# A change to a kernel

A Trainium2 kernel in raw Bass. Each change is traced through the code before it is run; then its result is given, and at the end why.

## The inputs

From the reference program:

~~~python
D_MODEL = 1024
BATCH = 1
SEQ = 1024
DEPTH = 2
DEC_BATCH = 8
DEC_SEQ = 1
PAST_LEN = 2048
PAGE_SIZE = 128
A_HEADS = 4
A_DK = 128
A_DV = 128
HGRN_CHUNK = 64
B_HEADS = 8
B_KV_HEADS = 2
B_GROUP = B_HEADS // B_KV_HEADS
B_HD = 64
L_CMP = 32
D_CMP = 16
CMP_HID = 64
L_SLC = 64
N_SEL = 16
WINDOW = 512
Q_BLOCK = 128
SEL_FORCE = 1e9
CONV_DIM = D_MODEL
CONV_W = 3
D_FF = 2816
EPS = 1e-6
N_A = (DEPTH + 1) // 2
N_C = DEPTH // 2
AB_MIX = A_HEADS * A_DV + B_HEADS * B_HD
KV_W = 2 * B_KV_HEADS * B_HD
AB_SPLIT = (A_HEADS * A_DK, A_HEADS * A_DK, A_HEADS * A_DV, A_HEADS * A_DV,
            B_HEADS * B_HD, KV_W, KV_W, KV_W, 3 * B_HEADS)
AB_IN = sum(AB_SPLIT)
kernel_name = 'hgrn2_nsa_shortconv_convffn_step'
_drawn_inputs = setup_inputs
def setup_inputs(seed: int = 0) -> dict:
    key = jax.random.key(seed)
    ks = iter(jax.random.split(key, 32))
    def nrm(shape, scale):
        return jax.random.normal(next(ks), shape, jnp.float32) * scale
    def gain(shape):
        return 1.0 + nrm(shape, 0.05)
    n_pages = PAST_LEN // PAGE_SIZE
    n_used = DEC_BATCH * n_pages
    n_pool = (5 * n_used + 3) // 4
    wb = min(WINDOW, PAST_LEN)
    page_table = jax.random.permutation(next(ks), n_pool)[:n_used].reshape(DEC_BATCH, n_pages).astype(jnp.int32)
    return {
        'x_prompt': nrm((BATCH, SEQ, D_MODEL), 1.0),
        'x_sample': nrm((DEC_BATCH, DEC_SEQ, D_MODEL), 1.0),
        'cache_cmp_kv': nrm((n_pool, PAGE_SIZE, N_A, 2, B_KV_HEADS, B_HD), 1.0),
        'cache_slc_kv': nrm((n_pool, PAGE_SIZE, N_A, 2, B_KV_HEADS, B_HD), 1.0),
        'state_win_kv': nrm((N_A, DEC_BATCH, wb, 2, B_KV_HEADS, B_HD), 1.0),
        'state_hgrn': nrm((N_A, DEC_BATCH, A_HEADS, A_DK, A_DV), 0.5),
        'state_sconv': nrm((N_C, DEC_BATCH, CONV_W - 1, CONV_DIM), 1.0),
        'state_ffn': nrm((DEPTH, DEC_BATCH, CONV_W - 1, 2 * D_FF), 1.0),
        'page_table': page_table,
        'norm_mix': gain((DEPTH, D_MODEL)),
        'norm_ffn': gain((DEPTH, D_MODEL)),
        'norm_final': gain((D_MODEL,)),
        'ab_w_in': nrm((N_A, D_MODEL, AB_IN), D_MODEL ** -0.5),
        'ab_w_out': nrm((N_A, AB_MIX, D_MODEL), AB_MIX ** -0.5),
        'hgrn_lb_logits': nrm((N_A + 1, A_HEADS * A_DK), 0.5),
        'hgrn_norm': gain((N_A, A_HEADS * A_DV)),
        'cmp_pe': nrm((N_A, 2, L_CMP, B_HD), 0.5),
        'cmp_w1': nrm((N_A, 2, L_CMP * B_HD, CMP_HID), (L_CMP * B_HD) ** -0.5),
        'cmp_w2': nrm((N_A, 2, CMP_HID, B_HD), CMP_HID ** -0.5),
        'c_w_in': nrm((N_C, D_MODEL, 3 * CONV_DIM), D_MODEL ** -0.5),
        'c_conv': nrm((N_C, CONV_W, CONV_DIM), CONV_W ** -0.5),
        'c_w_out': nrm((N_C, CONV_DIM, D_MODEL), CONV_DIM ** -0.5),
        'ffn_up': nrm((DEPTH, D_MODEL, 2 * D_FF), D_MODEL ** -0.5),
        'ffn_conv': nrm((DEPTH, CONV_W, 2 * D_FF), CONV_W ** -0.5),
        'ffn_down': nrm((DEPTH, D_FF, D_MODEL), D_FF ** -0.5),
    }
def setup_inputs(seed=0):
    import zlib
    import numpy as np
    out = dict(_drawn_inputs(seed))
    spreads = {}
    factors = {}
    for name, (base, spread) in spreads.items():
        noise = np.random.default_rng([zlib.crc32(name.encode()), seed]).standard_normal(out[name].shape)
        drawn = base * np.exp(spread * noise) if base else spread * noise
        out[name] = __import__('jax').numpy.asarray(drawn.astype(out[name].dtype))
    for name, factor in factors.items():
        out[name] = (out[name] * factor).astype(out[name].dtype)
    return out
~~~

## The kernel

This version passes the check below. Parts that the changes do not touch are left out, as marked.

~~~python
from contextlib import ExitStack, contextmanager
import numpy as np
import concourse.bass as bass
from concourse import mybir
F32 = mybir.dt.float32
F16 = mybir.dt.float16
I32 = mybir.dt.int32
ALU = mybir.AluOpType
ACT = mybir.ActivationFunctionType
AX_X = mybir.AxisListType.X
ds = bass.ds
P = 128
D = 1024
KD = D // P
T = 1024
NB = 8
TT = T + NB
NC = T // P
# ... lines 19 to 23 left out
HA = 4
LEV = 7
# ... lines 26 to 41 left out
class Chain:
    def __init__(self, engine, sem):
        self.engine, self.sem, self.base, self.k = engine, sem, 0, 0
# ... lines 45 to 49 left out
    def link(self, instruction):
        self.up(instruction)
        self.settle()
    @contextmanager
    def turns(self, count, per):
        start = self.base + self.k
        with self.engine.Fori(0, count) as i:
            self.base, self.k = i * per + start, 0
            yield i
            assert self.k == per, f"the body raises {self.k} times, not {per}"
        self.base, self.k = start + count * per, 0
def at(i, per, first):
    return first if i is None else i * per + first
HEAD_TILES = 5
HEAD_PS = HEAD_TILES + 1 + 1 + NC + 1
PLAN = {}
PLAN_N = {}
def plan():
    u, w = 2, 0
    for name, tiles, chunks in (
        ("norm0", 1, 0), ("heads", HA * HEAD_PS, HA * HEAD_TILES), ("kv", 12, 6), ("gates", 1, 0),
# ... lines 71 to 83 left out
def program(nc, x, wk8, wdn, small, cst, hmask, s_hgrn, wgate, pages, cmp_t, slc_kt, slc_v, win_kt, win_v, state_win,
            w1, w2, pe_t, csn, bias_w, bias_s, tri, table, table_c, s_ff, w_ff, s_sc, w_sc,
            o_y, o_hgrn_p, o_hgrn_s, o_cmp_p, o_slc_p, o_win_p, o_cmp_s, o_slc_s, o_win_s, o_sc, o_ff):
    with ExitStack() as ctx:
        def sb(name, shape, dt=F32):
            return ctx.enter_context(nc.sbuf_tensor(name, shape, dt))
        def sem(name):
            return ctx.enter_context(nc.semaphore(name))
# ... lines 92 to 94 left out
        R = sb("R", [P, 31900])
        sm = sb("sm", [P, NORMS * KD + 12])
        lb = sb("lb", [P, 5, HA])
# ... lines 98 to 100 left out
        PS = ctx.enter_context(nc.psum_tensor("PS", [P, 8, 512], F32))
# ... lines 102 to 118 left out
        QE = reg(o + 8200, T)
        KE = reg(o + 9224, T)
        VH = reg(o + 10248, NC + 2, P)
        AM = reg(o + 11528, 2, (LEV + 1) * P)
        AT = reg(o + 13576, 2, P)
        KN = reg(o + 13832, 2, P)
        OT = reg(o + 14088, TT)
        S = reg(o + 15120, P)
        EE = reg(o + 15248, NC)
        VMs = reg(o + 11528, NB, P)[0:NB]
        WG = sb("WG", [P, KD, 3 * HB])
        HM = sb("HM", [P, LEV + 1, P])
        KVT = reg(8256, 4, TT)
        VSL, VWN = reg(12384, NC, P), reg(13408, NC, P)
        SNT = reg(14432, 6, P)
        GT = reg(15200, NC + 1, 3 * HB)
# ... lines 135 to 161 left out
        HF = HM[:, :, :].rearrange("p a b -> p (a b)")
# ... lines 163 to 166 left out
        TAB, TABC = reg(15416, T + 640), reg(17080, NC, 64)
# ... lines 168 to 171 left out
        U = [reg(WK + n * WKW, WKW) for n in range(2)]
        Y = [reg(WK + (2 + n) * WKW, TT) for n in range(2)]
        o = WK + 4 * WKW
        FS = reg(o, 2 * KF, 2, NB)
        FW = reg(o + 704, 2 * KF, 3)
        FO = reg(o + 836, 2 * KF, 2 * (NB + 1))
        CSS = reg(o + 1628, KD, 2, NB)
        CSW = reg(o + 1756, KD, 3)
        CO = reg(o + 1780, KD, 2 * (NB + 1))
        SQ = [reg(WK + n * WKW + 2, TT) for n in range(2)]
        FWD = reg(31668, 2 * KF)
        def halves(v):
            return v.bitcast(F16)
        H2 = halves(hT[:, :, :].rearrange("p a b -> p (a b)")).rearrange("p (k s n) -> p k s n", s=2, n=TT)
        Z2 = halves(reg(0, KF * TT)).rearrange("p (k s n) -> p k s n", s=2, n=TT)
        W2H = halves(reg(28852, 2 * WCH)).rearrange("p (w s n) -> p w s n", w=2, s=2)
        HN = reg(0, KD, TT)
        ACC, RS = reg(WK + 2 * WKW, TT), reg(WK + 3 * WKW, TT)
        x_in = [sem(f"x_in{k}") for k in range(KD)]
        c_in = sem("c_in")
        w_in = [sem(f"w_in{n}") for n in range(2)]
        ps_full = sem("ps_full")
        ps_free = [sem(f"ps_free{n}") for n in range(2)]
        sq_here = sem("sq_here")
        acc_here = sem("acc_here")
        h_here = sem("h_here")
        lb_exp = sem("lb_exp")
        lb_sum = sem("lb_sum")
        f_here = sem("f_here")
        k_here = sem("k_here")
        la_here = sem("la_here")
        a_here = sem("a_here")
        diff_here = sem("diff_here")
        exp_here = sem("exp_here")
        g_here = sem("g_here")
        sl_in = sem("sl_in")
        vm_here = sem("vm_here")
        sn_here = sem("sn_here")
        so_here = sem("so_here")
# ... lines 211 to 216 stand in the diff
        s_out = sem("s_out")
        half_used = sem("half_used")
        nat_out = sem("nat_out")
        snat_out = sem("snat_out")
        w1_zero = sem("w1_zero")
        w1_in = sem("w1_in")
        xc_in = [sem(f"xc_in{n}") for n in range(2)]
        xc_sw = [sem(f"xc_sw{n}") for n in range(2)]
        vec_in = sem("vec_in")
        win_in = sem("win_in")
        bias_in = sem("bias_in")
        tri_in = sem("tri_in")
        qb_zero = sem("qb_zero")
        qb_here = sem("qb_here")
        sx_max = sem("sx_max")
        sx_exp = sem("sx_exp")
        pc_here = sem("pc_here")
        kb_in = [sem(f"kb_in{n}") for n in range(2)]
        kb_sw = [sem(f"kb_sw{n}") for n in range(2)]
        kb_used = sem("kb_used")
        vb_in = [sem(f"vb_in{n}") for n in range(2)]
        vb_sw = [sem(f"vb_sw{n}") for n in range(2)]
        vb_used = sem("vb_used")
        rank_done = sem("rank_done")
        sp_here = sem("sp_here")
        win_copied = sem("win_copied")
        tab_in = sem("tab_in")
        sc_full = sem("sc_full")
        sc_free = sem("sc_free")
        mx_here = sem("mx_here")
        ex_here = sem("ex_here")
        rg_here = sem("rg_here")
        t_full = sem("t_full")
        t_free = sem("t_free")
        pv_full = sem("pv_full")
        pv_free = sem("pv_free")
        ob_here = sem("ob_here")
        rd_here = sem("rd_here")
        pw_here = sem("pw_here")
# ... lines 256 to 283 left out
        def bank(u):
            return PS[:, 3 * (u % 2):3 * (u % 2) + 3, :]
        def wide(u):
            return bank(u)[:, :, 0:TW]
# ... lines 288 to 291 left out
        def wait_free(e, u, i=None, per=0):
            e.wait_ge(ps_free[u % 2], at(i, per // 2, u // 2))
        def wait_emptied(e, u, i=None, per=0):
            wait_free(e, u + 2, i, per)
# ... lines 296 to 298 left out
        HP2, HT2 = 2 * HEAD_PS, 2 * HEAD_TILES
# ... lines 300 to 306 left out
        groups = [-(-(i + 1 + min(i + 1, 5) + 1) // 4) for i in range(NC)]
        def blocks(i):
            wide_ones = ([("slc", t, (NC - 1 - i + t) * P) for t in range(i + 1)]
                         + [("win", t, T + (4 - i + t) * P) for t in range(max(0, i - 4), i + 1)])
            return wide_ones[:1] + [("cmp", 0, T + 640)] + wide_ones[1:]
        units = [(i, j, half) for i in range(NC) for j in range(HA) for half in range(2)]
# ... lines 313 to 322 left out
        def spans(i):
            return ((1, slice((NC - 1 - i) * P, T)), (2, slice(T + (4 - min(i, 4)) * P, T + 640)),
# ... lines 325 to 345 left out
        def samples(engine, load, part, signals, turns=(0, NB // 2)):
            with engine.Fori(0, turns[1] - turns[0]) as i:
                for b in range(2):
                    load(engine, part, signals, i + turns[0], b)
# ... lines 350 to 354 left out
        def split_high(act, c, i=None, per=0, width=D):
            n = c % 2
            act.wait_ge(w_in[n], at(i, 8 * per, 16 * ((W_M + c) // 2 + 1)))
            act.activation(W2H[:, n, 0, 0:width], W[:, n, 0:width], ACT.Copy, scale=UNIT).then_inc(wh_here, 1)
# ... lines 359 to 364 left out
        def _(sp):
# ... lines 366 to 369 left out
            sp.dma_start(HM[:, :, :], hmask).then_inc(c_in, 16)
# ... lines 371 to 374 left out
            with sp.Fori(0, HA // 2) as i:
                for hh in range(2):
                    for k in range(HEAD_TILES):
                        w = W_H + hh * HEAD_TILES + k
                        wait_full(sp, U_H + hh * HEAD_PS + k, i, HP2)
# ... lines 380 to 386 left out
            sp.wait_ge(s_out, 16 * (HA + 1))
# ... lines 388 to 394 left out
            sp.wait_ge(mix_here, HA)
# ... lines 396 to 468 left out
            sp.wait_ge(s_out, 16 * 5)
        @block.gpsimd
        def _(pool):
            pool.memset(eps[:, 0:1], EPS).then_inc(ps_free[0], 1)
            pool.memset(eps[:, 1:2], 0.0).then_inc(ps_free[1], 1)
            pool.memset(eps[:, 2:3], 0.0).then_inc(acc_here, 2)
            pool.memset(eps[:, 3:4], 0.0).then_inc(sn_out, 16)
            pool.memset(eps[:, 4:5], 0.0).then_inc(s_out, 16)
# ... lines 477 to 481 left out
            with pool.Fori(0, HA // 2) as i:
                for hh in range(2):
# ... lines 484 to 489 left out
                    wait_emptied(pool, u + 1, i, HP2)
# ... lines 491 to 497 left out
                    pool.wait_ge(s_here, at(i, 2 * (NC + 1), hh * (NC + 1) + 1))
                    pool.tensor_tensor(QE, QE, QT[:, 0:T], ALU.mult)
# ... lines 500 to 503 left out
            pool.wait_ge(mix_here, HA)
            pool.wait_ge(s_out, 16 * (HA + 1))
# ... lines 506 to 516 left out
            for k in range(HA):
# ... lines 518 to 560 left out
        @block.scalar
        def _(act):
            act.wait_ge(lb_sum, 1)
            act.activation(lb[:, 1:3, :], lb[:, 1:3, :], ACT.Exp).then_inc(lb_exp, 1)
            for k in range(KD):
                act.wait_ge(x_in[k], 16)
                act.wait_ge(acc_here, k + 1)
                act.activation(SQ[k % 2], xT[:, k, :], ACT.Square).then_inc(sq_here, 1)
            wait_full(act, U_N0)
            act.activation(three(RS), wide(U_N0), ACT.Sqrt, bias=eps[:, 0:1]).then_inc(ps_free[U_N0 % 2], 1)
            with act.Fori(0, HA // 2) as i:
                for hh in range(2):
                    u = U_H + hh * HEAD_PS
                    h = i * 2 + hh
                    wait_full(act, u, i, HP2)
                    act.activation(three(FT), wide(u), ACT.Sigmoid).then_inc(ps_free[u % 2], 1)
                    act.wait_ge(f_here, at(i, 2, hh + 1))
                    act.activation(AL, FT, ACT.Ln).then_inc(la_here, 1)
                    wait_full(act, u + 1, i, HP2)
                    act.activation(three(QT), wide(u + 1), ACT.Copy).then_inc(ps_free[(u + 1) % 2], 1)
                    act.wait_ge(a_here, at(i, 2 * NC, (hh + 1) * NC))
                    act.activation(QE, AL[:, 0:T], ACT.Exp).then_inc(exp_here, 1)
                    for lev in range(LEV):
                        act.wait_ge(diff_here, at(i, 2 * (LEV + 1), hh * (LEV + 1) + lev + 1))
                        act.activation(G[:, lev, :], G[:, lev, :], ACT.Exp).then_inc(exp_here, 1)
                    act.wait_ge(diff_here, at(i, 2 * (LEV + 1), (hh + 1) * (LEV + 1)))
                    act.activation(KE, KE, ACT.Exp).then_inc(exp_here, 1)
                    wait_full(act, u + 2, i, HP2)
                    act.activation(three(VT), wide(u + 2), ACT.Copy).then_inc(ps_free[u % 2], 1)
                    wait_full(act, u + 3, i, HP2)
                    act.activation(three(mix[:, ds(h, 1), :].rearrange("p a n -> p (a n)")), wide(u + 3), ACT.Sigmoid
                                   ).then_inc(ps_free[(u + 1) % 2], 1)
                    wait_full(act, u + 4, i, HP2)
                    act.activation(three(mix[:, ds(h + HA, 1), :].rearrange("p a n -> p (a n)")), wide(u + 4), ACT.Copy,
                                   scale=HD ** -0.5).then_inc(ps_free[u % 2], 1)
                    wait_full(act, u + 5, i, HP2)
                    v = bank(u + 5)
                    for n in range(2):
                        act.activation(VH[:, 4 * n:4 * n + 4, :], v[:, n, :].rearrange("p (a b) -> p a b", b=P), ACT.Copy)
                    act.activation(VH[0:NB, NC:NC + 2, :], v[0:NB, 2, 0:2 * P].rearrange("p (a b) -> p a b", b=P),
# ... lines 601 to 609 stand in the diff
                    act.activation(G[:, 2, :], bank(u + 15)[:, 0:2, :].rearrange("p a b -> p (a b)"), ACT.Sqrt, bias=eps[:, 0:1])
                    act.activation(G[:, 3, 0:NB], bank(u + 15)[:, 2, 0:NB], ACT.Sqrt,
                                   bias=eps[:, 0:1]).then_inc(ps_free[(u + 1) % 2], 1)
            act.wait_ge(sn_out, 16 * (HA + 1))
            kv_out = (o_cmp_p[:, 0], o_cmp_p[:, 1], o_slc_p[:, 0], o_slc_p[:, 1], o_win_p[:, 0], o_win_p[:, 1])
            kv_out_s = (o_cmp_s[:, 0], o_cmp_s[:, 1], o_slc_s[:, 0], o_slc_s[:, 1], o_win_s[:, WIN - 1, 0],
                        o_win_s[:, WIN - 1, 1])
            held = (KVT[:, 0, :], KVT[:, 1, :], KVT[:, 2, :], VX, KVT[:, 3, :], VX)
            turned = (NAT[:, 0], NAT[:, 1], NAT[:, 2], VSL.rearrange("p a b -> p (a b)"), NAT[:, 3],
                      VWN.rearrange("p a b -> p (a b)"))
            def hold(n):
                wait_full(act, kv_tile[n])
                act.activation(three(held[n]), wide(kv_tile[n]), ACT.Copy).then_inc(ps_free[kv_tile[n] % 2], 1)
            def turn(n):
                u = kv_turn[n]
                wait_full(act, u)
                act.activation(turned[n], bank(u)[:, 0:2, :].rearrange("p a b -> p (a b)"), ACT.Copy)
                act.activation(SNT[0:NB, n, :], bank(u)[0:NB, 2, 0:P], ACT.Copy).then_inc(ps_free[u % 2], 1)
                wait_emptied(act, u)
                rows = turned[n].rearrange("p (c d) -> p c d", d=P)
                if n >= 4:
                    rows = rows[:, NC - WIN // P:]
                act.dma_start(kv_out[n].rearrange("(c p) d -> p c d", p=P), rows).then_inc(nat_out, 16)
                act.dma_start(kv_out_s[n], SNT[0:NB, n, :]).then_inc(snat_out, 16)
            hold(0)
            act.wait_ge(mix_here, HA)
            for n in range(1, 6):
                hold(n)
                turn(n - 1)
            turn(5)
            wait_full(act, U_G)
            act.activation(GT[:, 0:NC, :].rearrange("p a b -> p (a b)"), bank(U_G)[:, 0, 0:NC * 24], ACT.Sigmoid)
            act.activation(GT[0:NB, NC, :], bank(U_G)[0:NB, 0, NC * 24:(NC + 1) * 24], ACT.Sigmoid
                           ).then_inc(ps_free[U_G % 2], 1)
            def squeeze(n, u, i, per, cols):
                hid = bank(u)
                wait_full(act, u, i, per)
                if i is None:
                    act.activation(PB, hid[:, 2, 0:2], ACT.Copy).then_inc(pb_here, 1)
                    act.wait_ge(pb_here, 1)
                act.activation(HID[:, 0, 0:cols], hid[:, 0, 0:cols], ACT.Silu, bias=PB[:, 0:1])
                act.activation(HID[:, 1, 0:cols], hid[:, 1, 0:cols], ACT.Silu, bias=PB[:, 1:2]).then_inc(ps_free[u % 2], 1)
                wait_full(act, u + 1, i, per)
                kv = bank(u + 1)
                act.activation(KC[:, ds(n, 1), 0:cols], kv[:, 0:1, 0:cols], ACT.Copy)
                act.activation(VC[0:cols, ds(n, 1), :], kv[0:cols, 1:2, 0:P], ACT.Copy).then_inc(ps_free[(u + 1) % 2], 1)
# ... lines 656 to 687 left out
            def heads_out(pair):
                i, j = pair // HA, pair % HA
                act.wait_ge(pv_full, 2 * pair + 2)
                act.activation(mix[:, HA + j, i * P:(i + 1) * P], PS[:, 6 + pair % 2, 0:P], ACT.Copy).then_inc(pv_free, 1)
            def second(n, i, j, half):
                for g in range(groups[i]):
                    m = len(blocks(i)[4 * g:4 * g + 4])
                    act.wait_ge(t_full, group_at[n] + g + 1)
                    act.activation(PT[:, half, 4 * g * P:(4 * g + m) * P], PS[:, 4 + (group_at[n] + g) % 2, 0:m * P], ACT.Copy
# ... lines 697 to 704 left out
            act.wait_ge(pv_free, HA * NC)
            for k in range(HA, 2 * HA):
                act.activation(H2[:, k, 0, :], mix[:, k, :], ACT.Copy).then_inc(mix_hb, 1)
# ... lines 708 to 710 left out
            def after_norm(norm):
                u = PLAN[f"norm{norm}"][0]
                wait_full(act, u)
                act.activation(three(RS), wide(u), ACT.Sqrt, bias=eps[:, 0:1]).then_inc(ps_free[u % 2], 1)
                if norm < 4:
                    for k in range(KD):
                        act.wait_ge(t_here, KD * (norm - 1) + k + 1)
                        act.activation(H2[:, k, 0, :], HN[:, k, :], ACT.Copy).then_inc(hi_here, 1)
# ... lines 719 to 744 left out
            def ffn_up(name, tiles, pairs):
                u, c = PLAN[name][0], STEP[name]
                def turn(i, widths):
                    for p in range(2):
                        for n in range(2):
# ... lines 750 to 755 left out
                            act.activation(three(U[n][:, 2:2 + TT]), wide(t), ACT.Copy, scale=1 / UNIT).then_inc(u_here, 1)
                            act.activation(three(Y[n]), wide(t), ACT.Copy, scale=FWD[:, ds(i * 4 + k, 1)]
                                           ).then_inc(ps_free[t % 2], 1)
# ... lines 759 to 761 left out
                        act.activation(Z2[:, ds(i * 2 + p, 1), 0, :], Y[0].unsqueeze(1), ACT.Copy).then_inc(zhi_here, 1)
# ... lines 763 to 765 left out
            def last_tap(n, sent):
                act.wait_ge(up_in, 16 * sent)
                act.activation(FWD, FW[:, :, 2], ACT.Copy, scale=1 / UNIT).then_inc(fwd_here, 1)
# ... lines 769 to 772 left out
            down_squares("down0", 2, 2 * KF, 0)
            u, c = PLAN["conv_in"][0], STEP["conv_in"]
            with act.Fori(0, KD // 2) as i:
                for n in range(2):
                    v = u + 3 * n
                    wait_full(act, v, i, 6)
                    split_high(act, c + 3 * n + 2, i, 6)
                    act.wait_ge(u_here, at(i, 2, 2 * KF + n))
                    act.activation(three(Y[0]), wide(v), ACT.Copy, scale=1 / UNIT).then_inc(ps_free[v % 2], 1)
                    wait_full(act, v + 1, i, 6)
                    split_high(act, c + 3 * n + 3, i, 6)
                    wait_full(act, v + 2, i, 6)
                    split_high(act, c + 3 * n + 4, i, 6)
                    wait_emptied(act, v + 2, i, 6)
                    act.activation(Z2[:, ds(i * 2 + n, 1), 0, :], Y[1].unsqueeze(1), ACT.Copy).then_inc(cy_hi, 1)
            stage_squares("conv_out", 3, 2 * KF + KD)
            last_tap(2, 6)
            ffn_up("up1", 2 * KF + KD, KF)
            down_squares("down1", 4, 4 * KF + KD, KD, last=True)
        @block.vector
        def _(dve):
            own = Chain(dve, dve_done)
            dve.memset(ACC, 0.0).then_inc(dve_done, 1)
            own.k += 1
            dve.wait_ge(c_in, 16 * 5)
            lg = sm[:, NORMS * KD:NORMS * KD + 8].rearrange("p (a h) -> p a h", a=2)
            own.link(dve.tensor_tensor(lb[:, 0, :], lg[:, 0, :], lg[:, 1, :], ALU.max))
            dve.tensor_tensor(lb[:, 1, :], lg[:, 0, :], lb[:, 0, :], ALU.subtract)
            dve.tensor_tensor(lb[:, 2, :], lg[:, 1, :], lb[:, 0, :], ALU.subtract).then_inc(lb_sum, 1)
            dve.wait_ge(lb_exp, 1)
            own.link(dve.tensor_tensor(lb[:, 0, :], lb[:, 1, :], lb[:, 2, :], ALU.add))
            own.link(dve.reciprocal(lb[:, 0, :], lb[:, 0, :]))
            own.link(dve.tensor_tensor(lb[:, 3, :], lb[:, 1, :], lb[:, 0, :], ALU.mult))
            own.link(dve.tensor_scalar(lb[:, 4, :], lb[:, 3, :], -1.0, 1.0, ALU.mult, ALU.add))
            for k in range(KD):
                dve.wait_ge(sq_here, k + 1)
                dve.wait_ge(acc_here, k + 2)
                dve.tensor_tensor(ACC, ACC, SQ[k % 2], ALU.add).then_inc(acc_here, 1)
            wait_emptied(dve, U_N0)
            own.link(dve.reciprocal(RS, RS))
# ... lines 813 to 819 stand in the diff
                    wait_emptied(dve, u, i, HP2)
                    dve.tensor_scalar(FT, FT, lb[:, 4, ds(h, 1)], lb[:, 3, ds(h, 1)], ALU.mult, ALU.add
                                      ).then_inc(f_here, 1)
                    dve.wait_ge(la_here, at(i, 2, hh + 1))
                    for c in range(NC):
                        a = AL[:, c * P:(c + 1) * P]
                        dve.tensor_tensor_scan(a, ones, a, 0.0, ALU.mult, ALU.add).then_inc(a_here, 1)
                    dve.wait_ge(a_here, at(i, 2 * NC, (hh + 1) * NC))
                    for lev in range(LEV):
                        m = 1 << lev
                        a = AL[:, 0:T].rearrange("p (n t m) -> p n t m", t=2, m=m)
                        g = G[:, lev, :].rearrange("p (n t m) -> p n t m", t=2, m=m)
                        mid = a[:, :, 0, m - 1:m].to_broadcast([P, T // (2 * m), m])
                        dve.tensor_tensor(g[:, :, 0, :], mid, a[:, :, 0, :], ALU.subtract)
                        dve.tensor_tensor(g[:, :, 1, :], a[:, :, 1, :], mid, ALU.subtract).then_inc(diff_here, 1)
                    a = AL[:, 0:T].rearrange("p (n m) -> p n m", m=P)
                    dve.tensor_tensor(KE.rearrange("p (n m) -> p n m", m=P), a[:, :, P - 1:P].to_broadcast([P, NC, P]),
                                      a, ALU.subtract).then_inc(diff_here, 1)
                    dve.wait_ge(exp_here, at(i, 2 * (LEV + 2), hh * (LEV + 2) + 1))
                    dve.tensor_copy(EE.unsqueeze(2), QE.rearrange("p (n m) -> p n m", m=P)[:, :, P - 1:P]
                                    ).then_inc(s_here, 1)
                    wait_emptied(dve, u + 5, i, HP2)
                    dve.tensor_tensor(VMs, VH[0:NB, NC:NC + 1, :].to_broadcast([NB, NB, P]),
                                      ident[0:NB, 0:NB].unsqueeze(2).to_broadcast([NB, NB, P]), ALU.mult
                                      ).then_inc(vm_here, 1)
                    wait_full(dve, u + 6, i, HP2)
                    dve.wait_ge(sl_in, at(i, 32, 16 * (hh + 1)))
                    dve.wait_ge(sn_out, at(i, 32, 16 * (hh + 1)))
                    ps = bank(u + 6)
                    for b in range(NB):
                        ins = dve.scalar_tensor_tensor(SN[:, b, :], SL[:, b, :], FT[:, T + b:T + b + 1],
                                                       ps[:, b // 4, (b % 4) * P:(b % 4 + 1) * P], ALU.mult, ALU.add)
# ... lines 852 to 875 stand in the diff
                    gain = sm[:, ds(h + (NORMS * KD + 8), 1)]
                    own.up(dve.scalar_tensor_tensor(OT[:, 0:T], OT[:, 0:T], gain, G[:, 2, :], ALU.mult, ALU.mult))
                    own.link(dve.scalar_tensor_tensor(OT[:, T:TT], OT[:, T:TT], gain, G[:, 3, 0:NB], ALU.mult, ALU.mult))
                    m = mix[:, ds(h, 1), :].rearrange("p a n -> p (a n)")
                    dve.tensor_tensor(m, m, OT, ALU.mult).then_inc(mix_here, 1)
            dve.wait_ge(w1_in, 16 * 6)
            for k in range(2):
                own.up(dve.tensor_scalar(PEB[:, k, :], W1[:, k, 0, :], PE_T[:, k, 0:1], None, ALU.mult))
            for r in range(1, CMP):
                own.settle()
                for k in range(2):
                    ins = dve.scalar_tensor_tensor(PEB[:, k, :], W1[:, k, r, :], PE_T[:, k, r:r + 1], PEB[:, k, :],
                                                   ALU.mult, ALU.add)
                    if r < CMP - 1:
                        own.up(ins)
                    else:
                        ins.then_inc(peb_here, 1)
            wait_full(dve, U_S - 1)
            dve.wait_ge(qb_zero, 1)
            qf = QB.rearrange("p b c -> p (b c)")
            for half in range(2):
                rows = slice(64 * half, 64 * half + 64)
                for j in range(HA):
                    ins = dve.tensor_copy(qf[rows, j + 4 * half:j + 4 * half + 72 * (NB - 1) + 1:72],
                                          mix[rows, HA + j, T:TT])
            ins.then_inc(qb_here, 1)
            wait_full(dve, U_S)
            ps = bank(U_S)
            dve.tensor_tensor(G24, ps[0:64, 1, 0:24], H24, ALU.mult)
            dve.tensor_tensor(PC[:, 0:NCS], ps[0:64, 0, 0:NCS], BC, ALU.add).then_inc(ps_free[U_S % 2], 1)
            wait_emptied(dve, U_S)
            own.link(dve.tensor_reduce(GS, G24.rearrange("p (h c) -> p c h", c=3), AX_X, ALU.add))
            dve.tensor_reduce(NM[:, 0:1], PC[:, 0:NCS], AX_X, ALU.max, negate=True).then_inc(sx_max, 1)
            wait_full(dve, U_S + 1)
            ps = bank(U_S + 1)
            dve.wait_ge(vec_in, 32)
            dve.tensor_tensor(SW[:, 0:WIN], ps[0:64, 0, :], BW[:, 0:WIN], ALU.add)
            dve.tensor_tensor(SW[:, WIN:WIN + 1], ps[0:64, 1, 0:1], BW[:, WIN:WIN + 1], ALU.add
                              ).then_inc(ps_free[(U_S + 1) % 2], 1)
            wait_emptied(dve, U_S + 1)
            dve.tensor_reduce(NM[:, 2:3], SW, AX_X, ALU.max, negate=True).then_inc(sx_max, 1)
            dve.wait_ge(sx_exp, 1)
            own.link(dve.reciprocal(RI[:, 0:1], DS[:, 0:1]))
# ... lines 919 to 922 left out
            dve.tensor_copy(IT[0:NCS], bank(U_S + 2)[0:NCS, 0, 0:64]).then_inc(ps_free[U_S % 2], 1)
            dve.wait_ge(sx_exp, 2)
            own.link(dve.reciprocal(RI[:, 2:3], DS[:, 2:3]))
            dve.tensor_scalar(SW, SW, RI[:, 2:3], GS[:, 2:3], ALU.mult, ALU.mult).then_inc(sw_here, 1)
            wait_full(dve, U_S + 3)
            ps = bank(U_S + 3)
            dve.tensor_copy(SCO, ps[0:64, 0, 0:NBLK])
            dve.tensor_copy(PCT[0:NCS], ps[0:NCS, 1, 0:64]).then_inc(ps_free[(U_S + 3) % 2], 1)
            wait_emptied(dve, U_S + 3)
            own.link(dve.memset(SCO[:, 0:1], 1e9))
            own.link(dve.memset(SCO[:, NBLK - 2:NBLK], 1e9))
# ... lines 934 to 937 left out
            own.link(dve.tensor_tensor(TB, other, mine, ALU.is_equal))
            own.link(dve.tensor_tensor(TB, TB, TRI, ALU.mult))
            own.link(dve.tensor_tensor(TA, TA, TB, ALU.add))
            own.link(dve.tensor_reduce(RANK, TA, AX_X, ALU.add))
# ... lines 942 to 945 left out
            own.link(dve.tensor_tensor(sb3, sb3, SELB[:, 0:NBLK - 1].unsqueeze(2).to_broadcast([64, NBLK - 1, 64]), ALU.add))
            wait_full(dve, U_S + 5)
            d, e = bank(U_S + 4), bank(U_S + 5)
            flat = "p a b -> p (a b)"
            dve.tensor_tensor(SX[:, PAST:PAST + 1], d[0:64, 2, 0:1], SB[:, PAST:PAST + 1], ALU.add)
            dve.tensor_tensor(SX[:, 0:1024], d[0:64, 0:2, :].rearrange(flat), SB[:, 0:1024], ALU.add
                              ).then_inc(ps_free[U_S % 2], 1)
            dve.tensor_tensor(SX[:, 1024:PAST], e[0:64, 0:2, :].rearrange(flat), SB[:, 1024:PAST], ALU.add
                              ).then_inc(ps_free[(U_S + 1) % 2], 1)
            wait_emptied(dve, U_S + 4)
            wait_emptied(dve, U_S + 5)
            dve.tensor_reduce(NM[:, 1:2], SX, AX_X, ALU.max, negate=True).then_inc(sx_max, 1)
            dve.wait_ge(sx_exp, 3)
            own.link(dve.reciprocal(RI[:, 1:2], DS[:, 1:2]))
            own.link(dve.tensor_scalar(SX, SX, RI[:, 1:2], GS[:, 1:2], ALU.mult, ALU.mult))
# ... lines 961 to 964 left out
            ps = bank(U_S + 6)
            dve.tensor_copy(PTS.rearrange(flat), ps[:, 0:2, :].rearrange(flat))
            dve.tensor_copy(PTW.rearrange(flat), ps[:, 2, 0:256])
            dve.tensor_copy(PN.rearrange(flat), ps[0:NB, 2, 256:384]).then_inc(ps_free[U_S % 2], 1)
            wait_full(dve, U_S + 7)
            own.link(dve.tensor_reduce(OB, bank(U_S + 7)[:, 0, 0:320].rearrange("p (a c) -> p c a", c=64), AX_X, ALU.add))
            ob = OB.rearrange("p (b h) -> p h b", h=HB)
            dve.tensor_copy(mix[0:64, HA:2 * HA, T:TT], ob[0:64, 0:HA, :])
            dve.tensor_copy(mix[64:128, HA:2 * HA, T:TT], ob[64:128, HA:2 * HA, :]).then_inc(ps_free[(U_S + 7) % 2], 1)
# ... lines 974 to 977 left out
            psf = PS[:, :, :].rearrange(flat)
            dve.wait_ge(tab_in, 32)
            def first(n, i, j, half):
# ... lines 981 to 983 left out
                for c, cols in spans(i):
                    tab = TABC[:, i, 0:NCP] if c == 0 else TAB[:, cols]
                    ins = dve.scalar_tensor_tensor(SS[:, n % 3, cols], tab, NSL[:, j + 4 * half:j + 4 * half + 1],
                                                   psf[:, cols], ALU.mult, ALU.add)
                ins.then_inc(sc_free, 1)
                dve.wait_ge(sc_free, n + 1)
                for c, cols in spans(i):
                    ins = dve.tensor_reduce(NG[:, n % 3, c:c + 1], SS[:, n % 3, cols], AX_X, ALU.max, negate=True)
# ... lines 992 to 1018 left out
            dve.wait_ge(mix_a, HA)
            for k in range(HA, 2 * HA):
                dve.wait_ge(mix_hb, k - HA + 1)
                dve.tensor_tensor(H2[:, k, 1, :], mix[:, k, :], H2[:, k, 0, :], ALU.subtract).then_inc(mix_b, 1)
            def add_tile(u, k, n, norm, i):
                wait_full(dve, u + n, i, 2)
                t = xT[:, ds(k, 1), :].rearrange("p a (n m) -> p (a n) m", n=TN)
                dve.scalar_tensor_tensor(t, wide(u + n), 1 / UNIT, t, ALU.mult, ALU.add).then_inc(ps_free[(u + n) % 2], 1)
                dve.wait_ge(sq_here, at(i, 2, KD * norm + n + 1))
                dve.wait_ge(acc_here, at(i, 2, KD * norm + n + 2))
                dve.tensor_tensor(ACC, ACC, SQ[n], ALU.add).then_inc(acc_here, 1)
            def normed(norm):
                wait_emptied(dve, PLAN[f"norm{norm}"][0])
                own.link(dve.reciprocal(RS, RS))
# ... lines 1033 to 1040 left out
            def residual(name, norm):
                u, c = PLAN[name][0], STEP[name]
                own.link(dve.memset(ACC, 0.0))
# ... lines 1044 to 1048 left out
            def down_residual(name, norm, last=False):
                u, c = PLAN[name][0], STEP[name]
                own.link(dve.memset(ACC, 0.0))
# ... lines 1052 to 1061 left out
            def taps(y, row, old, weight, last=None):
                own.up(dve.scalar_tensor_tensor(y[:, 0:T], row[:, 1:1 + T], weight(1), y[:, 0:T], ALU.mult, ALU.add))
                own.link(dve.scalar_tensor_tensor(y[:, T:TT], old(1), weight(1), y[:, T:TT], ALU.mult, ALU.add))
                own.up(dve.scalar_tensor_tensor(y[:, 0:T], row[:, 0:T], weight(0), y[:, 0:T], ALU.mult, ALU.add))
                ins = dve.scalar_tensor_tensor(y[:, T:TT], old(0), weight(0), y[:, T:TT], ALU.mult, ALU.add)
                if last is None:
                    own.link(ins)
                else:
                    ins.then_inc(last, 1)
            def ffn_up(name, tiles, pairs):
# ... lines 1072 to 1083 left out
                with own.turns(KF // 2 - 1, 14) as i:
# ... lines 1085 to 1091 left out
            with own.turns(KD // 2, 8) as i:
                for n in range(2):
# ... lines 1094 to 1104 left out
                    dve.tensor_scalar(Y[1], U[n][:, 2:2 + TT], CSW[:, ds(t, 1), 2], None, ALU.mult
                                      ).then_inc(ps_free[(v + 1) % 2], 1)
# ... lines 1107 to 1111 left out
                    dve.scalar_tensor_tensor(three(Y[1]), wide(v + 2), 1 / UNIT, three(Y[1]), ALU.mult, ALU.mult
                                             ).then_inc(ps_free[v % 2], 1)
# ... lines 1114 to 1119 left out
        def _(pe):
# ... lines 1121 to 1136 left out
                ins.then_inc(ps_full, 1)
            norm(U_N0, 0)
            pe.wait_ge(h_here, KD)
            with pe.Fori(0, HA // 2) as i:
                for hh in range(2):
                    u = U_H + hh * HEAD_PS
                    for k in range(HEAD_TILES):
                        tile(u + k, W_H + hh * HEAD_TILES + k, hT, i, HP2, HT2)
                    wait_free(pe, u + 5, i, HP2)
                    wait_emptied(pe, u + 2, i, HP2)
                    pe.wait_ge(k_here, at(i, 2, hh + 1))
                    ps = bank(u + 5)
                    for c in range(NC):
                        pe.transpose(ps[:, c // 4, (c % 4) * P:(c % 4 + 1) * P], VT[:, c * P:(c + 1) * P], ident)
                    pe.transpose(ps[0:NB, 2, 0:P], VT[:, T:TT], ident)
                    pe.transpose(ps[0:NB, 2, P:2 * P], KT[:, T:TT], ident).then_inc(ps_full, 1)
                    wait_free(pe, u + 6, i, HP2)
                    pe.wait_ge(vm_here, at(i, 2, hh + 1))
                    pss = bank(u + 6)
                    for n in range(2):
                        ins = pe.matmul(pss[:, n, :], VH[0:NB, NC + 1, :], VMs[:, 4 * n:4 * n + 4, :],
                                        start=True, stop=True)
                    ins.then_inc(ps_full, 1)
                    def att(c):
                        uc = u + 7 + c
                        wait_free(pe, uc, i, HP2)
                        ps = bank(uc)
                        tok = slice(c * P, (c + 1) * P)
                        pe.matmul(ps[:, 0, 0:P], KT[:, tok], QT[:, tok], start=True, stop=True)
                        for lev in range(LEV):
                            n = lev + 1
                            pe.matmul(ps[:, n // 4, (n % 4) * P:(n % 4 + 1) * P], G[:, lev, tok], G[:, lev, tok],
                                      start=True, stop=True)
                        pe.transpose(ps[:, 2, 0:P], KE[:, tok], ident).then_inc(ps_full, 1)
                    pe.wait_ge(g_here, at(i, 2 * (LEV + 1), (hh + 1) * (LEV + 1)))
                    att(0)
                    pe.wait_ge(sn_here, at(i, 2, hh + 1))
                    for b in range(NB):
                        ins = pe.matmul(pss[:, 2, b:b + 1], SN[:, b, :], QT[:, T + b:T + b + 1], start=True, stop=True)
                    ins.then_inc(so_here, 1)
# ... lines 1177 to 1190 stand in the diff
                    ps = bank(u + 15)
                    for n in range(2):
                        pe.matmul(ps[:, n, :], mean_v, G[:, 0, n * 512:(n + 1) * 512], start=True, stop=True)
                    pe.matmul(ps[:, 2, 0:NB], mean_v, G[:, 1, 0:NB], start=True, stop=True).then_inc(ps_full, 1)
            held = (KVT[:, 0, :], KVT[:, 1, :], KVT[:, 2, :], VX, KVT[:, 3, :], VX)
            def turn(n):
                u = kv_turn[n]
                wait_free(pe, u)
                wait_emptied(pe, kv_tile[n])
                ps = bank(u)
                for c in range(NC):
                    pe.transpose(ps[:, c // 4, (c % 4) * P:(c % 4 + 1) * P], held[n][:, c * P:(c + 1) * P], ident)
                pe.transpose(ps[0:NB, 2, 0:P], held[n][:, T:TT], ident).then_inc(ps_full, 1)
            tile(kv_tile[0], W_KV, hT)
            for n in range(1, 6):
                tile(kv_tile[n], W_KV + n, hT)
                turn(n - 1)
            turn(5)
            wait_free(pe, U_G)
            for c in range(NC + 1):
                tok = slice(c * P, min((c + 1) * P, TT))
                for k in range(KD):
                    ins = pe.matmul(bank(U_G)[0:min(P, TT - c * P), 0, c * 24:(c + 1) * 24], hT[:, k, tok], WG[:, k, :],
                                    start=(k == 0), stop=(k == KD - 1))
            ins.then_inc(ps_full, 1)
            def squeeze(u, i, per, cols, source):
                wait_free(pe, u, i, per)
                ps = bank(u)
                for k in range(2):
                    for r in range(CMP):
                        ins = pe.matmul(ps[:, k, 0:cols], W1[:, k, r, :], source(k, r), start=(r == 0), stop=(r == CMP - 1))
                if i is None:
                    pe.wait_ge(peb_here, 2)
                    for k in range(2):
                        ins = pe.matmul(ps[:, 2, k:k + 1], PEB[:, k, :], ones[:, 0:1], start=True, stop=True)
                ins.then_inc(ps_full, 1)
                wait_free(pe, u + 1, i, per)
                wait_emptied(pe, u, i, per)
                kv = bank(u + 1)
# ... lines 1230 to 1243 left out
            ps = bank(U_S)
            pe.matmul(ps[0:64, 1, 0:24], B8T, GT[0:NB, NC, :], start=True, stop=True)
# ... lines 1246 to 1250 left out
            ps = bank(U_S + 1)
# ... lines 1252 to 1259 left out
            pe.matmul(bank(U_S + 2)[0:NCS, 0, 0:64], PC[:, 0:NCS], SAME, start=True, stop=True).then_inc(ps_full, 1)
            wait_free(pe, U_S + 3)
            ps = bank(U_S + 3)
# ... lines 1263 to 1268 left out
            d, e = bank(U_S + 4), bank(U_S + 5)
# ... lines 1270 to 1283 left out
            ps = bank(U_S + 6)
# ... lines 1285 to 1294 left out
            ps = bank(U_S + 7)
# ... lines 1296 to 1311 left out
            def first(n, i, j, half):
                rows = slice(64 * half, 64 * half + 64)
                q = mix[rows, HA + j, i * P:(i + 1) * P]
                psf = PS[:, :, :].rearrange("p a b -> p (a b)")
# ... lines 1316 to 1325 left out
            def second(n, i, j, half):
                bl = blocks(i)
                rows = slice(64 * half, 64 * half + 64)
                def values(g):
# ... lines 1330 to 1332 left out
                    for b, (kind, t, _) in enumerate(bl[4 * g:4 * g + 4]):
# ... lines 1334 to 1338 left out
                        ins = pe.matmul(PS[rows, 6 + n // 2 % 2, 0:P], v, p, start=(g == b == 0),
# ... lines 1340 to 1342 left out
                for g in range(groups[i]):
                    if group_at[n] + g >= 2:
                        pe.wait_ge(t_free, group_at[n] + g - 1)
                    for b, (kind, _, c) in enumerate(bl[4 * g:4 * g + 4]):
                        m = NCP if kind == "cmp" else P
                        ins = pe.transpose(PS[0:m, 4 + (group_at[n] + g) % 2, b * P:(b + 1) * P],
# ... lines 1349 to 1356 left out
            pe.wait_ge(pv_free, HA * NC)
# ... lines 1358 to 1391 left out
            stage("mix_out", H2, lambda f: pe.wait_ge(*((mix_a, f + 1) if f < HA else (mix_b, f - HA + 1))))
# ... lines 1393 to 1402 left out
def kernel(**inputs):
# ... lines 1404 to 1414 left out
    pair = [np.concatenate([j * HD + r(HD), (j + HA) * HD + r(HD)]) for j in range(HA)]
    chunks = []
    for h in range(HA):
        chunks += [columns(ab, off + h * P + r(P)) for off in (512, 0, 1024, 1536)] + [columns(ab, 2048 + pair[h])]
    chunks += [columns(ab, 2560 + n * P + r(P)) for n in range(6)]
    mixed = np.concatenate([r(HA * P)] + [HA * P + p for p in pair])
# ... lines 1421 to 1443 left out
    csn[0:64, 0:64] = row[:, None] // HA == row[None] // HA
# ... lines 1445 to 1461 left out
    dist_c = (r(NC) * P)[None, :, None] + r(P)[:, None, None] - (r(64) * STRIDE + CMP - 1)[None, None]
# ... lines 1463 to 1481 left out
    made = {
        "o_y": (P, KD, TT), "o_hgrn_p": (HA, P, P), "o_hgrn_s": (NB, HA, P, P), "o_cmp_p": (T, 2, P), "o_slc_p": (T, 2, P),
# ... lines 1484 to 1510 left out
~~~

## The check

Each version is built for the chip and then run in the instruction-level simulator with its race detector on. The run must end, and the outputs must be finite and agree with the reference within bounds. A version can fail by a data race, a semaphore race, a deadlock, NaN or inf, wrong values, a read of memory that it has not written, or a refusal by the build. The simulator fills memory that was never written with NaN and refuses most reads of bytes that still belong to an earlier tile.

## Change 1, to the kernel above

~~~diff
--- before.py
+++ after.py
@@ -211,6 +211,7 @@
         at_here = sem("at_here")
         oc_here = sem("oc_here")
         s_here = sem("s_here")
+        ot_here = sem("ot_here")
         ot_sq = sem("ot_sq")
         mix_here = sem("mix_here")
         sn_out = sem("sn_out")
@@ -601,9 +602,13 @@
                                    ACT.Copy).then_inc(ps_free[(u + 1) % 2], 1)
                     act.wait_ge(sn_here, at(i, 2, hh + 1))
                     act.dma_start(o_hgrn_s[:, ds(h, 1)].rearrange("b a k v -> k (b a) v"), SN).then_inc(sn_out, 16)
+                    for c in range(NC):
+                        act.wait_ge(oc_here, at(i, 2 * NC, hh * NC + c + 1))
+                        act.activation(OT[:, c * P:(c + 1) * P], PS[:, 6 + c % 2, 0:P], ACT.Copy).then_inc(ot_here, 1)
                     act.wait_ge(s_here, at(i, 2 * (NC + 1), (hh + 1) * (NC + 1)))
                     act.dma_start(o_hgrn_p[ds(h, 1)].rearrange("a k v -> k a v"), S.unsqueeze(1)).then_inc(s_out, 16)
                     wait_emptied(act, u + 14, i, HP2)
+                    act.wait_ge(ot_here, at(i, 2 * NC, (hh + 1) * NC))
                     act.activation(G[:, 0, 0:T], OT[:, 0:T], ACT.Square)
                     act.activation(G[:, 1, 0:NB], OT[:, T:TT], ACT.Square).then_inc(ot_sq, 1)
                     wait_full(act, u + 15, i, HP2)
@@ -813,7 +818,7 @@
             for k in range(KD):
                 dve.scalar_tensor_tensor(hT[:, k, :], xT[:, k, :], sm[:, k:k + 1], RS, ALU.mult, ALU.mult
                                          ).then_inc(h_here, 1)
-            with own.turns(HA // 2, 2 * 11) as i:
+            with own.turns(HA // 2, 2 * 3) as i:
                 for hh in range(2):
                     u = U_H + hh * HEAD_PS
                     h = i * 2 + hh
@@ -852,24 +857,30 @@
                     ins.then_inc(sn_here, 1)
                     dve.wait_ge(so_here, at(i, 2, hh + 1))
                     dve.tensor_copy(OT[:, T:TT], ps[:, 2, 0:NB]).then_inc(ps_free[u % 2], 1)
+                    def state(c):
+                        new = PS[:, 6 + c % 2, P:2 * P]
+                        dve.wait_ge(oc_here, at(i, 2 * NC, hh * NC + c + 1))
+                        if c == 0:
+                            dve.wait_ge(s_out, at(i, 32, 16 * (hh + 1)))
+                            dve.tensor_copy(S, new).then_inc(s_here, 1)
+                        else:
+                            dve.wait_ge(s_here, at(i, 2 * (NC + 1), hh * (NC + 1) + c + 1))
+                            dve.scalar_tensor_tensor(S, S, EE[:, c:c + 1], new, ALU.mult, ALU.add).then_inc(s_here, 1)
                     for c in range(NC):
                         uc = u + 7 + c
                         ps = bank(uc)
                         wait_full(dve, uc, i, HP2)
                         am = AM[:, c % 2, :]
-                        own.link(dve.tensor_tensor(am, ps[:, 0:2, :].rearrange("p a b -> p (a b)"),
-                                                   HM[:, :, :].rearrange("p a b -> p (a b)"), ALU.mult))
-                        dve.tensor_reduce(AT[:, c % 2, :], am.rearrange("p (l t) -> p t l", t=P), AX_X, ALU.add)
-                        dve.tensor_copy(KN[:, c % 2, :], ps[:, 2, 0:P]).then_inc(at_here, 1)
-                        dve.wait_ge(oc_here, at(i, 2 * NC, hh * NC + c + 1))
-                        if c == 0:
-                            dve.wait_ge(s_out, at(i, 32, 16 * (hh + 1)))
-                            dve.tensor_copy(S, ps[:, 2, 2 * P:3 * P]).then_inc(s_here, 1)
-                        else:
-                            dve.wait_ge(s_here, at(i, 2 * (NC + 1), hh * (NC + 1) + c + 1))
-                            dve.scalar_tensor_tensor(S, S, EE[:, c:c + 1], ps[:, 2, 2 * P:3 * P], ALU.mult, ALU.add
-                                                     ).then_inc(s_here, 1)
-                        dve.tensor_copy(OT[:, c * P:(c + 1) * P], ps[:, 2, P:2 * P]).then_inc(ps_free[uc % 2], 1)
+                        dve.tensor_copy(KN[:, c % 2, :], ps[:, 2, 0:P])
+                        dve.tensor_tensor(am, ps[:, 0:2, :].rearrange("p a b -> p (a b)"),
+                                          HM[:, :, :].rearrange("p a b -> p (a b)"), ALU.mult
+                                          ).then_inc(ps_free[uc % 2], 1)
+                        wait_emptied(dve, uc, i, HP2)
+                        dve.tensor_reduce(AT[:, c % 2, :], am.rearrange("p (l t) -> p t l", t=P), AX_X, ALU.add
+                                          ).then_inc(at_here, 1)
+                        if c:
+                            state(c - 1)
+                    state(NC - 1)
                     wait_emptied(dve, u + 15, i, HP2)
                     dve.reciprocal(G[:, 2, :], G[:, 2, :])
                     own.link(dve.reciprocal(G[:, 3, 0:NB], G[:, 3, 0:NB]))
@@ -1177,14 +1188,16 @@
                     for c in range(NC):
                         if c + 1 < NC:
                             att(c + 1)
-                        ps = bank(u + 7 + c)
+                        ps = PS[:, 6 + c % 2, :]
                         tok = slice(c * P, (c + 1) * P)
                         pe.wait_ge(at_here, at(i, 2 * NC, hh * NC + c + 1))
-                        pe.matmul(ps[:, 2, P:2 * P], VH[:, c, :], AT[:, c % 2, :], start=True, stop=(c == 0))
+                        if c >= 2:
+                            pe.wait_ge(ot_here, at(i, 2 * NC, hh * NC + c - 1))
+                        pe.matmul(ps[:, 0:P], VH[:, c, :], AT[:, c % 2, :], start=True, stop=(c == 0))
                         if c:
                             pe.wait_ge(s_here, at(i, 2 * (NC + 1), hh * (NC + 1) + c + 1))
-                            pe.matmul(ps[:, 2, P:2 * P], S, QE[:, tok], start=False, stop=True)
-                        pe.matmul(ps[:, 2, 2 * P:3 * P], KN[:, c % 2, :], VH[:, c, :], start=True, stop=True
+                            pe.matmul(ps[:, 0:P], S, QE[:, tok], start=False, stop=True)
+                        pe.matmul(ps[:, P:2 * P], KN[:, c % 2, :], VH[:, c, :], start=True, stop=True
                                   ).then_inc(oc_here, 1)
                     wait_free(pe, u + 15, i, HP2)
                     pe.wait_ge(ot_sq, at(i, 2, hh + 1))
~~~

### Trace

1. The diff, hunk by hunk.
 - Hunk 1 adds semaphore `ot_here`.
 - Hunk 2 (scalar engine) adds `NC` copies per head from `PS[:, 6 + c % 2, 0:P]` into `OT`, each raising `ot_here`, and a wait on `ot_here` before the squares.
 - Hunk 3 changes the chain count per turn from `2 * 11` to `2 * 3`.
 - Hunk 4 (vector engine) adds `state(c)`, which reads `PS[:, 6 + c % 2, P:2 * P]`, moves the release of `uc` onto the mask multiply, and runs `state` one chunk late.
 - Hunk 5 (tensor engine) moves three matmul outputs from bank 2 of the unit to bank 6 or 7 and adds an `ot_here` wait for `c >= 2`.

2. Chain count. The old head had eight `own.link` calls in the chunk loop plus three afterwards (`link` on `G[:, 3]`, `up`, `link`), which is 11. The eight are gone, so 3 remain per head and 6 per turn. The assertion in `turns` holds.

3. Does each unit still release once? Units u+7 to u+14 were released by the `OT` copy and are now released by the mask multiply, one increment each. The `KN` copy, the other reader of the unit, precedes it on the same strict FIFO queue. `wait_emptied(dve, uc)` asks for `uc // 2 + 1`. With u=3, c=0: uc=10, and the value wanted on `ps_free[0]` is 6. The tensor engine only filled unit 10 after unit 8 was emptied (value 5), so the sixth increment can only be unit 10's own. Unit 12 releases later on the same queue. The same holds at c=7, since u+16 cannot be full before. This is neither an ambiguous wait nor a cycle.

4. Does the vector engine read `am` too early? The multiply raises `ps_free` and `wait_emptied` precedes `tensor_reduce`, which replaces the old link. `AT` and `KN` at chunk c overwrite those of c-2. Iteration c-1 ran `state(c-2)`, which waited for `oc_here` at c-1, and that increment sits on the last matmul of chunk c-2. For c=0 of the next head, `state(NC - 1)` waited for all eight. `AM` also overlays `VMs`, but `wait_full(dve, u + 6)` follows the matmuls that read `VMs`. Closed.

5. Recurrence values. `EE` raises `s_here` to 1, `state(0)` to 2, `state(c)` to c+2. The tensor engine at c=1 waits for 2, at c=4 for 5, at c=7 for 8: each time `state(c-1)` is complete, so `S` holds the state before chunk c. `state(c)` overwrites `S` only after `oc_here` reaches c+1, when `S @ QE` of chunk c is done. `state(1)` waits for 2, so both `EE` and `S` are ready. The values are right for the first, middle and last chunk.

6. Overwrite of banks 6 and 7. At c=2 the tensor engine waits for `ot_here` >= 1, the copy of chunk 0 from bank 6. It has also waited for `at_here` >= 3, raised by the reduce of chunk 2, which stands behind `state(0)` on the vector queue. Both readers are through before bank 6 is written. At c=7, `ot_here` >= 6 covers chunk 5 and `at_here` >= 8 stands behind `state(5)`. Across heads, `ot_sq` follows the scalar waits for all `ot_here` and all `s_here`. Closed.

7. Accumulation bits. In one bank the order is `start=True` on 0:P, `start=False` on 0:P, then `start=True` on P:2P. The last clears the bits of the whole bank, but the first group has ended; at c=0 the first group is a single matmul. Data stays in place. `att(c + 1)` writes banks 0 to 5 only.

8. Is there a cycle among the engines? Chunk c on the tensor engine needs the reduce of c, `state(c-1)` and the copy of c-2. Iteration c on the vector engine needs `att(c)`, issued at tensor step c-1 (or before the loop for c=0), and then `oc_here` at c from step c-1. The scalar engine needs only `oc_here` and earlier events. At c=0 and c=1 no `ot_here` wait exists. The first `s_out` value is the pool's 16. No cycle appears.

9. `OT`. Scalar copies for the next head follow its `oc_here`, which follows its `at_here`, behind the previous head's vector reads of `OT`. The squares read 0:T after `ot_here` reaches 8 per head, and T:TT was written by the vector engine ahead of the chunk loop, on whose later increments the scalar engine waits. The `G` rows overwritten by the squares were last read by `att(7)`, complete before u+14 is emptied.

10. Do two engines use one bank at once? After `oc_here` reaches c+1, the scalar engine runs `act.activation(OT[...], PS[:, 6 + c % 2, 0:P], ACT.Copy)` and the vector engine runs `state(c)` on `PS[:, 6 + c % 2, P:2 * P]`. The columns are disjoint, but both lie in one 2 KiB bank on all four quadrants. Looking for an order: the copy raises `ot_here`, on which only the tensor and scalar engines wait. `state(c)` raises `s_here`, on which the scalar engine waits only after all eight copies. For middle chunks c=0 to 5 the tensor engine's waits order both before its next write, not against each other.

11. Timing. For c=3 the vector engine has a mask multiply and a reduce of 1024 elements each between `state(2)` and `state(3)`, so the scalar copy usually finishes first. At c=7, `state(NC - 1)` follows at once after `state(6)`. Both engines then stand waiting for the same `oc_here` value and start together, on bank 7. The Trainium skill's PSUM page says that any two different engines on one bank and quadrant at once raise a collision, a scalar read beside a vector read at disjoint columns included, with mostly wrong data. The old code let one engine read both results and had no such pair.

12. Weighing. Steps 2 to 9 close: counts, values, bits and progress all hold. Step 10 leaves one unordered same-bank pair per chunk, and step 11 makes it simultaneous at the last chunk of every head. The doubt is whether the check counts two reads as a bank conflict, since neither writes. The forecast is a PSUM bank conflict between the scalar copy into `OT` and the vector read in `state`; if reads are exempt, the version passes.

Verdict before the run: it fails with a data race (chance of passing: 45 in 100).

### Result

The version failed with a data race.

~~~text
PsumBankConflict: PSUM bank conflict (core 0): DVE READ(PS) and the earlier Activation READ(PS) both use PSUM bank 6, partitions 0-31, and nothing orders them: the earlier instruction is Activation instruction #30 and engine DVE is only synchronized with Activation instructions through #28.
Prior Instruction I-2686 : ACT Activation wait:S[oc_here]>=R[Activation_tmp_2617] out=[dt.float32@R_set+29504:[[31900, 128], [1, 128]]] in=[dt.float32@PS_set+3072:[[4096, 128], [1, 128]], 0, 1, 0] func=ActivationFunctionType.Copy  update:S[ot_here]++1
Current Instruction I-5582 : DVE TensorCopy wait:S[s_out]>=R[DVE_tmp_5548] out=[dt.float32@R_set+30536:[[31900, 128], [1, 128]]] in=[dt.float32@PS_set+3200:[[4096, 128], [1, 128]]]  update:S[s_here]++1
~~~

## Trying a fix

Step 10 found this pair, and step 12 doubted that reads count. The message's Activation READ is I-2686, raising `ot_here`; its DVE READ is I-5582, `state(0)`, on bank 6. DVE must wait for `ot_here`; one wait in `state` covers every chunk.

~~~diff
--- before.py
+++ after.py
@@ -861,4 +861,5 @@
                         new = PS[:, 6 + c % 2, P:2 * P]
                         dve.wait_ge(oc_here, at(i, 2 * NC, hh * NC + c + 1))
+                        dve.wait_ge(ot_here, at(i, 2 * NC, hh * NC + c + 1))
                         if c == 0:
                             dve.wait_ge(s_out, at(i, 32, 16 * (hh + 1)))
~~~

Each `state(c)` now starts after the scalar copy of chunk c, so bank 6 or 7 has one reader at a time. That copy needs `oc_here` and earlier scalar work, never `state(c)`, so no cycle forms. Counts match: eight `ot_here` increments a head, sixteen a turn, all from one in-order engine. Chain counts are unchanged. The remaining risk is a second fault behind the first, likely only in lines left out. Chance of passing: 88 in 100.

The patched version passed the check.

The pass confirms that ordering `state(c)` behind the scalar copy clears the conflict and leaves no second fault that the check finds; the patched version was not run on a chip. The patch cures the fault: while the results share a bank, the order is needed. It gives up the overlap of the two reads of a chunk, but scalar still evacuates `OT`. The `ot_here` wait makes `state`'s `oc_here` wait redundant. No other printed place needs mending.

## Why change 1 failed

The deciding rule is the check's: two engines in one PSUM bank on the same partitions need an order, even when both only read and their columns are disjoint. The Trainium skill's PSUM page states the same per bank and quadrant. In the kernel before the change, one vector queue read both results, so no two engines met there.

A chip would be harmed when the reads overlap: the page measured scalar and vector reads colliding at disjoint columns, with mostly wrong data. This kernel's overlap was not run.

The trace in hindsight. Step 10 decided it. Recounting the 11 and 3 links, the release value 6, and the `s_here`, `ot_here` and `at_here` values confirms them. Step 11 estimates timing and picks chunk 7 as the simultaneous case; the checker stopped already at chunk 0, since it tests order and not overlap, so that estimate was not tested. The result settles step 12's doubt: a read beside a read counts as a bank conflict.

To carry over. When part of a PSUM evacuation moves to another engine, list for each bank which engines touch it and what orders them; two engines that read the same partitions of a bank, even at disjoint columns, still need an order or separate banks.
